# A change to a kernel

A Trainium2 kernel in Tile. Each change is traced through the code before it is run; then its result is given, and at the end why.

## The inputs

From the reference program:

~~~python
D_MODEL = 1024
BATCH = 1
SEQ = 1024
DEPTH = 2
PLE_DIM = 256
MIX_WIDTH = D_MODEL
N_GROUPS_MIX = 4
GROUP_WIDTH = MIX_WIDTH // N_GROUPS_MIX
BLOCK = 128
MLA_HEADS = 4
MLA_Q_RANK = 256
MLA_KV_RANK = 128
MLA_NOPE = 64
MLA_ROPE = 32
MLA_V = GROUP_WIDTH // MLA_HEADS
ROPE_THETA = 10000.0
HY_WIDTH = GROUP_WIDTH
HY_ORDER = 2
HY_EMB = 33
HY_BANDS = (HY_EMB - 1) // 2
HY_FILTER_HIDDEN = 64
HY_FAST_DECAY = 0.3
HY_SLOW_DECAY = 1.5
HY_TARGET = 1e-2
SWA_HEADS = 4
SWA_KV_HEADS = 2
SWA_HEAD_DIM = GROUP_WIDTH // SWA_HEADS
SWA_WINDOW = 128
SSD_D_INNER = GROUP_WIDTH
SSD_HEAD_DIM = 64
SSD_HEADS = SSD_D_INNER // SSD_HEAD_DIM
SSD_GROUPS = 2
SSD_STATE = 128
SSD_CHUNK = BLOCK
D_FF = 2816
SHORT_CONV = 3
LN_EPS = 1e-5
RMS_EPS = 1e-6
NEG_INF = -1e30
ALPHA = (2.0 * DEPTH) ** 0.25
BETA = (8.0 * DEPTH) ** -0.25
IN_WIDTH = sum(IN_SPLITS)
IN_OFFSETS = [int(v) for v in np.cumsum(IN_SPLITS)[:-1]]
kernel_name = "hybrid_parallel_group_encoder"
~~~

The reference program's inputs, by name, type and shape:

~~~text
x: float32 [1, 1024, 1024]
p: float32 [2, 1, 1024, 256]
emb_ln_g: float32 [1024]
emb_ln_b: float32 [1024]
w_in: float32 [2, 1024, 2728]
mla_q_norm: float32 [2, 256]
mla_kv_norm: float32 [2, 128]
mla_w_uq: float32 [2, 256, 384]
mla_w_ukv: float32 [2, 128, 512]
hy_conv_w: float32 [2, 3, 768]
hy_conv_b: float32 [2, 768]
hy_f_w1: float32 [2, 33, 64]
hy_f_b1: float32 [2, 64]
hy_f_freq: float32 [2, 64]
hy_f_w2: float32 [2, 64, 64]
hy_f_b2: float32 [2, 64]
hy_f_w3: float32 [2, 64, 1024]
hy_bias: float32 [2, 2, 256]
swa_sink: float32 [2, 4]
ssd_conv_w: float32 [2, 3, 768]
ssd_conv_b: float32 [2, 768]
ssd_dt_bias: float32 [2, 2, 4]
ssd_a_log: float32 [2, 2, 4]
ssd_d: float32 [2, 2, 4]
mix_norm_g: float32 [2, 1024]
w_out: float32 [2, 1024, 1024]
ln1_g: float32 [2, 1024]
ln1_b: float32 [2, 1024]
ffn_w_gate: float32 [2, 1024, 2816]
ffn_w_up: float32 [2, 1024, 2816]
ffn_conv_w: float32 [2, 3, 2816]
ffn_conv_b: float32 [2, 2816]
ffn_w_down: float32 [2, 2816, 1024]
ln2_g: float32 [2, 1024]
ln2_b: float32 [2, 1024]
ple_w_proj: float32 [2, 256, 1024]
ple_w_gate: float32 [2, 1024, 1024]
ple_b_gate: float32 [2, 1024]
ln3_g: float32 [2, 1024]
ln3_b: float32 [2, 1024]
~~~

## The kernel

This version passes the check below. Parts that the changes do not touch are left out, as marked.

~~~python
import math
from contextlib import ExitStack, contextmanager
import numpy as np
import concourse.bass as bass
import concourse.tile as tile
from concourse import mybir
from concourse._compat import with_exitstack
F32 = mybir.dt.float32
F32R = mybir.dt.float32r
AF = mybir.ActivationFunctionType
ALU = mybir.AluOpType
AX = mybir.AxisListType
PSUM = bass.MemoryType.PSUM
DRAM = bass.MemoryType.DRAM
RIGHT = "right"
L, T, D, FF = 2, 1024, 1024, 2816
NF = FF // 128
ALPHA = (2.0 * L) ** 0.25
LN_EPS, RMS_EPS = 1e-5, 1e-6
SQ2 = math.sqrt(2.0)
GAMMA = {1: 0.0, 2: SQ2, 3: -SQ2}
CHUNKS = ((0, 2), (2, 4), (4, 7), (7, 10), (10, 13), (13, 16), (16, 19), (19, 22))
C_HYC, C_SSDC, C_FFC, C_GQ, C_GKV, C_MIX, C_D, C_MLP, C_SINK, C_DTB, C_ALOG = (
    0, 24, 48, 136, 138, 139, 147, 151, 154, 158, 166)
NPP = 174
T_CQ, T_CKV, T_HY, T_SQ, T_SK, T_SV, T_Z, T_X, T_B, T_C = 0, 2, 3, 9, 11, 12, 13, 15, 17, 19
NT_IN = 21
def r(ap):
    return ap.bitcast(F32)
def interleave(*flows):
    live = [[g, 0, n] for g, n in flows]
    while live:
        f = min(live, key=lambda f: f[1] / f[2])
        try:
            next(f[0])
            f[1] += 1
        except StopIteration:
            live.remove(f)
def stagger(items):
    items, live = iter(items), []
    while True:
        new = next(items, None)
        if new is not None:
            live.append(new)
        if not live:
            return
        for g in list(live):
            if next(g, live) is live:
                live.remove(g)
        yield
def run(flow):
    for _ in flow:
        pass
class Trunk:
    def __init__(self, ctx, tc, t):
        self.ctx, self.tc, self.nc, self.t = ctx, tc, tc.nc, t
    def pool(self, st, name, bufs=1, **kw):
        return st.enter_context(self.tc.tile_pool(name=name, bufs=bufs, **({} if "space" in kw else {"reuse_waits": "tile"}), **kw))
    @contextmanager
    def in_order(self, *engines):
        traced = self.nc.cur_bb.bb.instructions
        last = traced[-1]
        yield
        start = next(k for k in reversed(range(len(traced))) if traced[k] is last) + 1
        prev = {}
        for i in traced[start:]:
            if i.engine in engines:
                if i.engine in prev:
                    self.tc.add_manual_dep(i, prev[i.engine], mybir.DependencyInfo(
                        mybir.DependencyClass.NoSync, mybir.DependencyReason.DATA), reason="in_order")
                prev[i.engine] = i.name
    def act(self, out, in_, func=AF.Copy, **kw):
        self.nc.scalar.activation(out, in_, func, **kw)
    def tt(self, out, a, b, op, eng=None):
        (eng or self.nc.vector).tensor_tensor(out, a, b, op=op)
    def stt(self, out, a, s, b, op0, op1):
        self.nc.vector.scalar_tensor_tensor(out, a, s, b, op0=op0, op1=op1)
    def split(self, hi, lo, src, eng=None):
        self.act(hi, src)
        self.tt(lo, src, r(hi), ALU.subtract, eng)
    def mm(self, out, terms):
        n = len(terms)
        for i, (a, b) in enumerate(terms):
            ins = self.nc.tensor.matmul(out, a, b, start=i == 0, stop=i == n - 1)
        return ins.ins
    @staticmethod
    def p3(ahi, alo, bhi, blo):
        return [(ahi, bhi), (ahi, blo), (alo, bhi)]
    def one(self, dt=F32):
        return self.ps1.tile([128, 512], dt, name="ps", tag="ps")
    def two(self):
        return self.ps2.tile([128, 1024], F32, name="pp", tag="pp")
    def load_w(self, src, shape, pool=None, tag="whl", eng=None, bufs=None):
        nc = self.nc
        raw = self.wp.tile(shape, F32, name="wraw", tag="wraw", bufs=2)
        nc.sync.dma_start(raw, src)
        pool = pool or self.wp
        kw = {"bufs": 4} if pool is self.wp else {"bufs": bufs} if bufs else {}
        hi = pool.tile(shape, F32R, name="wh", tag=tag, **kw)
        lo = pool.tile(shape, F32R, name="wl", tag=tag, **kw)
        self.split(hi, lo, raw, eng or nc.gpsimd)
        return hi, lo
    def new_x(self):
        ts = [[[self.xp.tile([128, 4, 512], F32R, name="x", tag="X") for _ in range(2)] for _ in range(2)] for _ in range(2)]
        return tuple([[ts[hf][kg][i] for hf in range(2)] for kg in range(2)] for i in range(2))
    @staticmethod
    def xcol(x, k, c0, n):
        return x[k // 4][c0 // 512][:, k % 4, c0 % 512:c0 % 512 + n]
# ... lines 109 to 121 left out
    def to_x_after(self, x, H, t0, t1, ins, pair=False):
        with self.tc.issue_after(ins):
            for i in range(t0, t1):
                self.to_x(x, H[i], i, pair)
    def load_ln(self, pool, g, b):
        gt = pool.tile([128, D], F32, name="lng", tag="lng", bufs=1)
        bt = pool.tile([128, D], F32, name="lnb", tag="lnb", bufs=1)
        self.nc.sync.dma_start(gt, g.to_broadcast([128, D]))
        self.nc.sync.dma_start(bt, b.to_broadcast([128, D]))
        return gt, bt
    def layer_norm(self, h, gb, eps=None, first=None):
# ... lines 133 to 135 left out
        mv = self.sm.tile([128, 2], F32, name="mv")
        nc.vector.bn_aggr(mv, st)
        nb = self.sm.tile([128, 1], F32, name="nb")
        nc.vector.tensor_scalar(nb, mv[:, 0:1], -1.0, None, op0=ALU.mult)
        rs = self.sm.tile([128, 1], F32, name="rs")
        nc.gpsimd.tensor_tensor(rs, mv[:, 1:2], self.eps_ln if eps is None else eps, op=ALU.add)
        nc.gpsimd.tensor_tensor(rs, rs, self.mhalf, op=ALU.pow)
        nc.gpsimd.tensor_tensor(nb, nb, rs, op=ALU.mult)
        def scale():
            self.act(h, h, AF.Identity, scale=rs, bias=nb)
        def affine(fast=False, halves=False):
            if not halves:
                self.tt(h, h, gb[0], ALU.mult)
            for hf in range(2):
                cs = slice(hf * 512, (hf + 1) * 512)
                eng = nc.vector if hf and fast else nc.gpsimd
                if halves:
                    self.tt(h[:, cs], h[:, cs], gb[0][:, cs], ALU.mult, eng)
                self.tt(h[:, cs], h[:, cs], gb[1][:, cs], ALU.add, eng)
        return scale, affine
    def ln_half(self, h, i, st=None):
        if st is None:
            st = self.sm.tile([128, 2, 6], F32, name="st")
        self.nc.vector.bn_stats(st[:, i, :], h[:, i * 512:(i + 1) * 512])
        return st
    def constants(self):
        nc, t = self.nc, self.t
        cp = self.pool(self.ctx, "cst")
        self.ident = cp.tile([128, 128], F32, name="ident")
        nc.sync.dma_start(self.ident, t["c_ident"])
        self.tri = cp.tile([128, 2, 128], F32, name="tri")
        nc.sync.dma_start(self.tri, t["c_tri"])
        self.mask = cp.tile([128, 2, 128], F32R, name="mask")
        nc.gpsimd.dma_start(self.mask, t["c_mask"])
        self.identr = cp.tile([128, 128], F32R, name="identr")
        nc.gpsimd.dma_start(self.identr, t["c_ident"])
        one = cp.tile([128, 1], F32, name="ones")
        nc.vector.memset(one, 1.0)
        self.ones = one.to_broadcast([128, 128])
        self.rope = cp.tile([128, 2, 8, 2, 16], F32, name="rope")
        nc.sync.dma_start(self.rope, t["c_rope"])
        self.eps_ln = cp.tile([128, 1], F32, name="eps_ln")
        nc.vector.memset(self.eps_ln, LN_EPS)
        self.eps_ln1 = cp.tile([128, 1], F32, name="eps_ln1")
        nc.vector.memset(self.eps_ln1, LN_EPS / ALPHA ** 2)
        self.zero = cp.tile([128, 1], F32, name="zero")
        nc.vector.memset(self.zero, 0.0)
        self.mhalf = cp.tile([128, 1], F32, name="mhalf")
        nc.vector.memset(self.mhalf, -0.5)
        self.pp = []
        for l in range(L):
            p = cp.tile([128, NPP], F32, name=f"pp{l}")
            nc.sync.dma_start(p, t["pp"][l])
            self.pp.append(p)
    def build(self):
# ... lines 191 to 198 left out
        self.khat = [[self.dram.tile([128, 3 if q == 0 else 2, 512], F32, name=f"khat{l}_{q}")
# ... lines 200 to 213 left out
    def embed(self, mu):
        self.hres = self.dram.tile([T, D], F32, name="hres0")
        x = self.new_x()
        with ExitStack() as st:
            hp = self.pool(st, "hp0", 8)
            hs = []
            for tt in range(8):
                hs.append(hp.tile([128, D], F32, name="h", tag="h"))
# ... lines 222 to 234 left out
    def sin_of(self, fp, out, pre):
        nc = self.nc
        k = fp.tile([64, T], F32, name="k")
        nc.vector.tensor_scalar(k, pre, 1.0 / (2 * math.pi), 12582912.0, op0=ALU.mult, op1=ALU.add)
        nc.vector.tensor_scalar(k, k, 12582912.0, None, op0=ALU.subtract)
        c1 = 6.28125
        c2 = float(np.float32(np.round((2 * math.pi - c1) * 2 ** 21) / 2 ** 21))
        c3 = 2 * math.pi - c1 - c2
        for c in (c1, c2, c3):
            self.stt(pre, k, -c, pre, ALU.mult, ALU.add)
        nc.vector.tensor_scalar(pre, pre, 3.1415925, -3.1415925, op0=ALU.min, op1=ALU.max)
        self.act(out, pre, AF.Sin)
    def filters(self, l):
        nc, t, pp = self.nc, self.t, self.pp[l]
        with ExitStack() as st:
            f1 = self.pool(st, f"f1_{l}")
            s = f1.tile([128, T], F32R, name="s")
            sr = f1.tile([128, T], F32R, name="sr")
            w3h = f1.tile([128, T], F32R, name="w3h")
            w3l = f1.tile([128, T], F32R, name="w3l")
            with ExitStack() as s0:
                f0 = self.pool(s0, f"f0_{l}")
                feat = f0.tile([33, T], F32, name="feat")
                nc.sync.dma_start(feat, t["c_feat"])
                w1 = f0.tile([33, 64], F32, name="w1")
                nc.sync.dma_start(w1, t["hy_f_w1"][l])
                w2 = f0.tile([64, 64], F32, name="w2")
                nc.sync.dma_start(w2, t["hy_f_w2"][l])
                w3 = f0.tile([128, T], F32, name="w3")
# ... lines 264 to 267 left out
                for i, w in enumerate((w1, w2)):
                    pre = f0.tile([64, T], F32, name="pre")
# ... lines 270 to 274 left out
                    hn = f0.tile([64, T], F32, name=f"hn{i}")
# ... lines 276 to 288 left out
            for n in range(2):
                cn = slice(n * 256, (n + 1) * 256)
                bias = f2.tile([1, 256], F32, name="bias")
                nc.sync.dma_start(bias, t["hy_bias"][l, :, cn])
                km = fk.tile([128, 8, 256], F32, name="km")
                kp = fk.tile([128, 8, 256], F32, name="kp")
                for tt in range(8):
                    cs = slice(tt * 128, (tt + 1) * 128)
                    dec = f2.tile([128, 2, 256], F32, name="dec")
                    nc.sync.dma_start(dec, t["c_decay"][tt])
                    hk = f2.tile([128, 2, 256], F32, name="hk")
# ... lines 300 to 310 left out
                for q, hi, lo in self.bruun(f2, fl(km), fl(kp), 256):
                    fm = self.load_f(f2, "c_fwd", q)
                    kt = f2.tile([128, 2, 256], F32, name="kt")
# ... lines 314 to 319 left out
                    if q == 0:
                        k2 = f2.tile([128, 256], F32, name="k2", bufs=1)
# ... lines 322 to 327 left out
    def load_f(self, pool, name, q):
        m = pool.tile([128, 2, 2, 256], F32R, name=name, tag=name)
        self.nc.gpsimd.dma_start(m, self.t[name][q])
        return m[:, 0], m[:, 1]
    def bruun(self, pool, zm, zp, C):
        nc = self.nc
        def B(a, i, n):
            return a[:, i * C:(i + n) * C]
        for kind in range(4):
            w = pool.tile([128, 4 * C], F32, name="l1", tag="l1")
            if kind < 2:
                self.tt(w, B(zm, 0, 4), B(zm, 4, 4), ALU.subtract if kind else ALU.add, nc.gpsimd if kind else nc.vector)
            else:
                sg = SQ2 if kind == 2 else -SQ2
                if kind == 2:
                    t0 = pool.tile([128, 2 * C], F32, name="t0", tag="l1a", bufs=1)
                    t1 = pool.tile([128, 2 * C], F32, name="t1", tag="l1b", bufs=1)
# ... lines 345 to 348 left out
            if kind:
                bt = math.sqrt(2.0 - GAMMA[kind])
                u0 = pool.tile([128, 2 * C], F32, name="u0", tag="l2t", bufs=1)
                self.tt(B(u0, 0, 1), B(w, 0, 1), B(w, 2, 1), ALU.subtract)
                self.stt(B(u0, 1, 1), B(w, 3, 1), 1.0 - GAMMA[kind], B(w, 1, 1), ALU.mult, ALU.add)
            for s in range(2):
                v = pool.tile([128, 2 * C], F32, name="v", tag="l2")
# ... lines 356 to 361 left out
                hi = pool.tile([128, 2 * C], F32R, name="rh", tag="rh")
                lo = pool.tile([128, 2 * C], F32R, name="rl", tag="rl")
                self.split(hi, lo, v, nc.vector if s else nc.gpsimd)
                yield 2 * kind + s, hi, lo
    def conv_fft(self, l, n, pool, z, feature_major, out):
        nc = self.nc
        cn = slice(n * 256, (n + 1) * 256)
        def B(a, i, k):
            return a[:, :, i * 128:(i + k) * 128] if feature_major else a[:, i * 256:(i + k) * 256]
        def new(nb, name, **kw):
            if feature_major:
                return pool.tile([128, 2, nb * 128], F32, name=name, **kw)
            return pool.tile([128, nb * 256], F32, name=name, **kw)
        def spectrum(q, hi, lo):
            fm = self.load_f(pool, "c_fwd", q)
            kt = pool.tile([128, 2, 256], F32, name="kt")
# ... lines 378 to 384 left out
            a = pool.tile([128, 2, 256], F32, name="pa")
            b = pool.tile([128, 2, 256], F32, name="pb", bufs=1)
            if q == 0:
                k2 = pool.tile([128, 256], F32, name="k2", bufs=1)
# ... lines 389 to 391 left out
            else:
                self.tt(a, zv, kt[:, 0:1, :].to_broadcast([128, 2, 256]), ALU.mult)
            self.tt(b, zv, kt[:, 1:2, :].to_broadcast([128, 2, 256]), ALU.mult)
            self.tt(a[:, 0, :], a[:, 0, :], b[:, 1, :], ALU.subtract)
            self.tt(a[:, 1, :], a[:, 1, :], b[:, 0, :], ALU.add)
            ph = pool.tile([128, 2, 256], F32R, name="ph")
            pl = pool.tile([128, 2, 256], F32R, name="pl")
# ... lines 399 to 402 left out
        def inverse(q, ph, pl):
# ... lines 404 to 423 left out
            else:
# ... lines 425 to 428 left out
                self.tt(d, first, ov, ALU.subtract)
                self.stt(B(w, 0, 1), B(d, 1, 1), -1.0 / bt, B(s, 0, 1), ALU.mult, ALU.add)
                self.stt(B(w, 1, 1), B(d, 0, 1), -(1.0 - GAMMA[kind]) / bt, B(s, 1, 1), ALU.mult, ALU.add)
                self.act(B(w, 2, 1), B(d, 1, 1), scale=-1.0 / bt)
                self.act(B(w, 3, 1), B(d, 0, 1), scale=1.0 / bt)
            polys.append(w)
            if kind == 1:
                p, qq = polys
# ... lines 437 to 441 left out
            elif kind == 3:
                p, qq = polys[2:]
                ym = st["ym"]
                for i, (src, c) in enumerate(((2, -1 / SQ2), (0, -1 / SQ2), (2, -1 / SQ2), (0, 1 / SQ2))):
                    if i == 0:
                        self.tt(B(p, 2, 2), B(p, 2, 2), B(qq, 2, 2), ALU.subtract)
                        self.tt(B(ym, 0, 2), B(ym, 0, 2), B(qq, 0, 2), ALU.add, nc.gpsimd)
                        self.tt(B(ym, 2, 2), B(ym, 2, 2), B(qq, 2, 2), ALU.add, nc.gpsimd)
                        self.tt(B(p, 0, 2), B(p, 0, 2), B(qq, 0, 2), ALU.subtract)
                    self.stt(B(ym, 2 * i, 2), B(p, src, 2), c, B(ym, 2 * i, 2), ALU.mult, ALU.add)
        ahead = None
        for q, hi, lo in self.bruun(pool, z, z, 256):
# ... lines 454 to 460 left out
    def in_start(self, l, tile_i):
        if tile_i is None:
            raw = self.wp.tile([128, 8, 64], F32, name="wraw", tag="wraw", bufs=2)
            self.nc.sync.dma_start(raw, self.t["w_krdt"][l])
            w = self.wp.tile([128, 8, 2, 64], F32R, name="wh", tag="whl", bufs=4)
            self.split(w[:, :, 0], w[:, :, 1], raw, self.nc.gpsimd)
        else:
            w = self.load_w(self.t["w_in"][l, tile_i], [128, 8, 128])
        return w, self.two()
    def in_half(self, x, w, ps, hf):
        c0 = hf * 512
        if not isinstance(w, tuple):
            return self.hl_products(ps[:, c0:c0 + 512], [(w[:, k], self.xcol(x[0], k, c0, 512), self.xcol(x[1], k, c0, 512))
                                                         for k in range(8)])
        return self.mm(ps[:, c0:c0 + 512], [t for k in range(8) for t in self.p3(
            w[0][:, k, :], w[1][:, k, :], self.xcol(x[0], k, c0, 512), self.xcol(x[1], k, c0, 512))])
    def in_proj(self, l, x, tile_i):
        w, ps = self.in_start(l, tile_i)
        for hf in range(2):
            self.in_half(x, w, ps, hf)
            if hf == 0:
                yield
        return ps
    def conv3(self, out, ps, cw):
        self.act(out, ps, AF.Identity, scale=cw[:, 1:2], bias=cw[:, 3:4])
        self.stt(out[:, 1:T], ps[:, 0:T - 1], cw[:, 0:1], out[:, 1:T], ALU.mult, ALU.add)
        self.stt(out[:, 0:T - 1], ps[:, 1:T], cw[:, 2:3], out[:, 0:T - 1], ALU.mult, ALU.add)
    def mixers(self, l, x, mu, late, st0):
        nc, t, pp, tc = self.nc, self.t, self.pp[l], self.tc
        dr = lambda n, s: self.dram.tile(s, F32, name=f"{n}{l}")
        yd = [dr(f"y{g}", [128, 2, T]) for g in range(4)]
        x2d, zd = dr("x2", [128, 2, T]), dr("z", [128, 2, T])
        qd, kd, vd, cd = dr("sq", [128, 2, T]), dr("sk", [128, T]), dr("sv", [128, T]), dr("cq", [128, 3, T])
        xbc = [dr(n, [128, 2, T]) for n in ("xs", "bs", "cs")]
        res, sw = {}, ExitStack()
        ss = self.sm.tile([128, 4, 8], F32, name="ss")
        def scalars(su, ps):
            kd40 = self.wp.tile([40, T], F32, name="wraw", tag="wraw", bufs=2)
            self.act(kd40, ps[64:104])
            self.tt(kd40, kd40, ps[0:40], ALU.add)
            pt = self.one()
            ptv = pt[:, 0:320].rearrange("p (a b) -> p a b", b=40)
            for k in range(8):
                nc.tensor.transpose(ptv[:, k, :], kd40[:, k * 128:(k + 1) * 128], self.ident[0:40, 0:40])
            kr = mu.tile([128, 8, 32], F32, name="kr")
            krt = su.tile([128, 8, 32], F32, name="krt")
            v4 = lambda a: a.rearrange("p a (b c) -> p a b c", b=2)
            self.tt(v4(kr), v4(ptv[:, :, 0:32]), self.rope[:, 0], ALU.mult)
            self.tt(v4(krt), v4(ptv[:, :, 0:32])[:, :, ::-1, :], self.rope[:, 1], ALU.mult)
            self.tt(kr, kr, krt, ALU.add)
            res["kr"] = kr
            res["scal"] = self.ssd_scalars(l, su, ptv[:, :, 32:40])
        def plain(pr, ti, dst=None, func=AF.Copy):
            ps = yield from self.in_proj(l, x, ti)
            cv = pr.tile([128, T], F32, name="cv")
            self.act(cv, ps, func)
            if dst is not None:
                nc.sync.dma_start(dst, cv)
            return cv
        def rank_norm(pr, cvs, k0):
            n = len(cvs)
            for hf in range(2):
                cs = slice(hf * 512, (hf + 1) * 512)
                sq = pr.tile([128, 512], F32, name="csq", bufs=1)
                self.act(sq, cvs[0][:, cs], AF.Square)
                if n == 2:
                    s1 = self.one()
                    self.act(s1, cvs[1][:, cs], AF.Square)
                    self.tt(sq, sq, s1, ALU.add)
                rs = self.inv_rms(sq, 128 * n)
                for j, cv in enumerate(cvs):
                    k = C_GQ + k0 + j
                    self.stt(cv[:, cs], cv[:, cs], pp[:, k:k + 1], rs, ALU.mult, ALU.mult)
            for j, cv in enumerate(cvs):
                nc.sync.dma_start(cd[:, k0 + j], cv)
        def proj(pr, su, head, v, x1):
            scalars(su, head[0][1])
            yield
            def conv(ti, c0, ps=None, silu=False):
                if ps is None:
                    ps = yield from self.in_proj(l, x, ti)
                cv = pr.tile([128, T], F32, name="cv")
                self.conv3(cv, ps, pp[:, c0:c0 + 4])
                if silu:
                    self.act(cv, cv, AF.Silu)
                return cv
            def ssd_in(i, ps=None):
                cv = yield from conv(T_X + i, C_SSDC + 4 * i, ps, True)
                nc.sync.dma_start(xbc[i // 2][:, i % 2], cv)
            def turn(cv, i):
                dst = (v, x1)[i // 2]
                for hf in range(2):
                    pt = self.one()
                    for j in range(4):
                        c0 = (hf * 4 + j) * 128
                        nc.tensor.transpose(pt[:, j * 128:(j + 1) * 128], cv[:, c0:c0 + 128], self.ident)
                    self.act(dst[:, hf * 4:hf * 4 + 4, (i % 2) * 128:(i % 2) * 128 + 128],
                             pt.rearrange("p (j c) -> p j c", j=4))
            yield from ssd_in(0, head[1][1])
            yield
            for i in range(6):
                cv = yield from conv(T_HY + i, C_HYC + 4 * i)
                if i >= 4:
                    nc.sync.dma_start(x2d[:, i - 4, :], cv)
                else:
                    turn(cv, i)
                yield
            for i in range(1, 6):
                yield from ssd_in(i)
                yield
            yield from plain(pr, T_SV, vd)
            yield
            yield from plain(pr, T_SK, kd)
            yield
            for i in range(2):
                yield from plain(pr, T_SQ + i, qd[:, i])
                yield
            ckv = yield from plain(pr, T_CKV)
            yield
            rank_norm(pr, [ckv], 2)
            cq = [(yield from plain(pr, T_CQ))]
            yield
            cq.append((yield from plain(pr, T_CQ + 1)))
            yield
            rank_norm(pr, cq, 0)
            for i in range(2):
                yield from plain(pr, T_Z + i, zd[:, i], AF.Silu)
                yield
        def hyena(st, v, x1):
            yield from self.filters(l)
            hy = self.pool(st, f"hy{l}", 2)
            flat = lambda a: a.rearrange("p a c -> p (a c)")
            o = {}
            yield from self.conv_fft(l, 0, hy, flat(v), False, o)
            for i in range(4):
                cs = slice(i * 512, (i + 1) * 512)
                self.tt(flat(v)[:, cs], o["y"][:, cs], flat(x1)[:, cs], ALU.mult, nc.gpsimd if i % 2 else nc.vector)
            x2 = hu.tile([128, 2, T], F32, name="x2", tag="x1")
            nc.sync.dma_start(x2, x2d)
            for _ in range(3):
                yield
            yield from self.conv_fft(l, 1, hy, flat(v), True, o)
            for hf in range(2):
                cs = slice(hf * 512, (hf + 1) * 512)
                self.tt(x2[:, :, cs], x2[:, :, cs], o["y"][:, :, cs], ALU.mult, nc.gpsimd if hf else nc.vector)
                nc.sync.dma_start(yd[1][:, :, cs], x2[:, :, cs])
                yield
        su = None
        with ExitStack() as ssu:
            with ExitStack() as st:
# ... lines 611 to 617 left out
                hu = self.pool(st, f"hu{l}")
                pr = self.pool(st, f"pr{l}", 2)
                v = hu.tile([128, 8, 256], F32, name="v")
                x1 = hu.tile([128, 8, 256], F32, name="x1")
                interleave((hyena(st, v, x1), 27 + 8 + 3 + 8 + 2), (proj(pr, su, head, v, x1), 42))
            m1 = self.pool(st0, f"m1_{l}")
            w2 = self.pool(sw, f"w2_{l}", 2, side=RIGHT)
            att = {}
            with ExitStack() as st:
                mc = self.pool(st, f"mc{l}", 2)
                interleave((self.ssd(l, st, res["scal"], xbc, zd, yd[3]), 44), (self.swa(l, w2, yd[2], qd, kd, vd), 32),
                           (self.mla_keys(l, mc, m1, att, cd, res["kr"]), 50))
            sw.close()
        rows, ahead = {}, {}
        def out_ahead():
            for _ in range(28):
                yield
            rows[1] = self.out_weights(l, 1, self.wp)
            for hf in range(2):
                ahead[hf] = y = self.wp.tile([128, 2, 512], F32, name="wraw", tag="wraw", bufs=2)
                nc.sync.dma_start(y, yd[1][:, :, hf * 512:(hf + 1) * 512])
                yield
                sq = m2.tile([128, 2, 512], F32, name="sq", bufs=1)
                sums = self.squares(ss, 1, hf, [y[:, j] for j in range(2)], [sq[:, j] for j in range(2)])
                yield
                sums()
        with ExitStack() as sa:
            m2 = self.pool(sa, f"m2_{l}", 2)
            interleave((self.mla(l, m2, att, yd[0]), 40), (out_ahead(), 36))
        return yd, ss, rows, ahead
    def token_sums(self, sq):
        ps = self.one()[:, 0:4]
        for j in range(4):
            self.nc.tensor.matmul(ps[:, j:j + 1], sq[:, j * 128:(j + 1) * 128], self.ones[:, 0:1], start=True, stop=True)
        return ps
    def inv_rms(self, sq, n):
        nc = self.nc
        m = self.sm.tile([128, 4], F32, name="ms")
        nc.vector.tensor_scalar(m, self.token_sums(sq), 1.0 / n, RMS_EPS, op0=ALU.mult, op1=ALU.add)
        nc.gpsimd.tensor_tensor(m, m, self.mhalf.to_broadcast([128, 4]), op=ALU.pow)
        pb = self.one()
        for j in range(4):
            nc.tensor.matmul(pb[:, j * 128:(j + 1) * 128], m[:, j:j + 1].to_broadcast([128, 128]), self.ident, start=True, stop=True)
        return pb
    def squares(self, ss, g, hf, y, sq):
        for j in range(2):
            self.act(sq[j], y[j], AF.Square)
        self.tt(sq[0], sq[0], sq[1], ALU.add, self.nc.gpsimd)
        return lambda: self.nc.vector.tensor_copy(ss[:, g, hf * 4:hf * 4 + 4], self.token_sums(sq[0]))
    def ssd_scalars(self, l, mu, dtr):
        nc, pp = self.nc, self.pp[l]
        new = lambda n: mu.tile([128, 8, 8], F32, name=n)
        bc = lambda c: pp[:, c:c + 8].unsqueeze(1).to_broadcast([128, 8, 8])
        xx, e, z, z2, dt, A = (new(n) for n in ("s_x", "s_e", "s_z", "s_z2", "s_dt", "s_A"))
        self.tt(xx, dtr, bc(C_DTB), ALU.add)
# ... lines 673 to 682 left out
        self.tt(dt, dt, z, ALU.mult)
        self.stt(dt, xx, 0.0, dt, ALU.max, ALU.add)
        ea = mu.tile([128, 8], F32, name="s_ea")
        self.act(ea, pp[:, C_ALOG:C_ALOG + 8], AF.Exp)
        self.stt(A, dt, -1.0, ea.unsqueeze(1).to_broadcast([128, 8, 8]), ALU.mult, ALU.mult)
        acs, w, dec = new("s_acs"), new("s_w"), new("s_dec")
        ps = self.one()
        pv = ps[:, 0:128].rearrange("p (i c j) -> p i c j", i=2, c=8)
        for d in range(2):
            nc.tensor.matmul(pv[:, 0, :, d * 4:d * 4 + 4], self.tri[:, d, :], A[:, :, d * 4:d * 4 + 4], start=True, stop=True)
        nc.tensor.matmul(pv[:, 1], self.ones, A, start=True, stop=True)
        self.act(acs, pv[:, 0])
        self.tt(w, pv[:, 1], acs, ALU.subtract)
# ... lines 696 to 698 left out
        dsum = mu.tile([128, 2], F32, name="dsum")
# ... lines 700 to 704 left out
    def ssd(self, l, ss, scal, xbc, zd, yd):
# ... lines 706 to 708 left out
        for j in range(3):
            pair = self.xp.tile([128, 2, T], F32, name="xbc", tag="X")
            for g in range(2):
                nc.sync.dma_start(pair[:, g], xbc[j][:, g])
                res[j, g] = pair[:, g]
        s2 = self.pool(ss, f"sq{l}", 2)
        prev, xt = [], []
        for g in range(2):
            prev.append(self.xp.tile([128, 8, 2, 128], F32, name="prev", tag="X"))
            xt.append(self.xp.tile([128, 2, 8, 128], F32R, name="xt", tag="X"))
# ... lines 719 to 721 left out
        def jv(a, c, g, n):
            return a[:, c, :].rearrange("p (d h) -> p d h", d=2)[:, :, 2 * g:2 * g + 2].unsqueeze(3).to_broadcast([128, 2, 2, n])
        def states(c, g):
            cs = slice(c * 128, (c + 1) * 128)
            xT, BT = res[0, g], res[1, g]
            pt = self.one()
            nc.tensor.transpose(pt[:, 0:128], xT[:, cs], self.ident)
            nc.tensor.transpose(pt[:, 128:256], BT[:, cs], self.ident)
            yield
            bt = [s2.tile([128, 128], F32R, name=f"bt{i}", bufs=3) for i in range(2)]
# ... lines 732 to 735 left out
            xd = s2.tile([128, 2, 2, 64], F32, name="xd")
            xv = pt[:, 0:128].rearrange("p (h d) -> p h d", h=2).unsqueeze(1)
            self.tt(xd, xv.to_broadcast([128, 2, 2, 64]), jv(w, c, g, 64), ALU.mult)
            yield
            xh = [s2.tile([128, 256], F32R, name=f"xd{i}") for i in range(2)]
# ... lines 741 to 747 left out
            for h in range(2):
                hs = slice(h * 64, h * 64 + 64)
                if c < 7:
                    self.stt(prev[g][:, c + 1, 0, hs], prev[g][:, c, 0, hs], dec[:, c, g * 2 + h:g * 2 + h + 1], ps[:, hs],
                             ALU.mult, ALU.add)
            if c == 7:
                back(g)
        def back(g):
            for c in range(7, 0, -1):
                for h in range(2):
                    j = 4 + g * 2 + h
                    hs = slice(h * 64, h * 64 + 64)
                    self.stt(prev[g][:, c - 1, 1, hs], prev[g][:, c, 1, hs], dec[:, c, j:j + 1], prev[g][:, c - 1, 1, hs],
                             ALU.mult, ALU.add)
        def output(c, g):
            cs = slice(c * 128, (c + 1) * 128)
            bh = [s2.tile([128, 128], F32R, name=f"bh{i}", bufs=3) for i in range(2)]
            ch = [s2.tile([128, 128], F32R, name=f"ch{i}", bufs=3) for i in range(2)]
# ... lines 766 to 769 left out
            Lm = s2.tile([128, 2, 2, 128], F32, name="Lm", bufs=3)
            for d in range(2):
                for h in range(2):
                    j = d * 4 + g * 2 + h
                    nc.tensor.matmul(bv[:, d, h, :], self.identr, self.mask[:, d, :], start=True, stop=False)
                    nc.tensor.matmul(bv[:, d, h, :], A[:, c, j:j + 1].to_broadcast([128, 128]), self.tri[:, d, :],
                                     start=False, stop=True)
            yield
            for d in range(2):
# ... lines 779 to 781 left out
            ph = [s2.tile([128, 256], F32R, name=f"pr{i}") for i in range(2)]
# ... lines 783 to 789 left out
            wt = s2.tile([128, 2, 128], F32, name="wt")
            self.tt(wt, Lm[:, 0], Lm[:, 1], ALU.add)
            yield
            yo = s2.tile([128, 2, 2, 64], F32, name="yo")
# ... lines 794 to 798 left out
            wh = [s2.tile([128, 256], F32R, name=f"wt{i}") for i in range(2)]
# ... lines 800 to 803 left out
            yt = s2.tile([128, 128], F32, name="yt")
# ... lines 805 to 815 left out
        yield from stagger(f(c, g) for f, c, g in items)
        for g in range(2):
            nc.sync.dma_start(res[2, g], zd[:, g, :])
            x = self.wp.tile([128, T], F32, name="wraw", tag="wraw", bufs=2)
# ... lines 820 to 823 left out
        for hf in range(2):
# ... lines 825 to 828 left out
    def hl_products(self, out, terms):
        n = len(terms)
        order = [(i, j) for i in range(n) for j in range(2)]
        order[-2:] = order[:-3:-1]
        for k, (i, j) in enumerate(order):
            v = terms[i][0]
            ins = self.nc.tensor.matmul(out[0:64] if j else out, v[:, 0, :] if j else v.rearrange("p i d -> p (i d)"), terms[i][1 + j],
                                        start=k == 0, stop=k == 2 * n - 1)
        return ins.ins
    def mla_keys(self, l, mc, m1, att, cd, kr):
        nc, t = self.nc, self.t
        V = att["V"] = m1.tile([128, 8, 4, 2, 64], F32R, name="V")
# ... lines 841 to 843 left out
        raw = self.wp.tile([128, T], F32, name="wraw", tag="wraw", bufs=2)
        nc.sync.dma_start(raw, cd[:, 2])
        ck = [self.wp.tile([128, T], F32R, name="ck", tag="whl", bufs=4) for i in range(2)]
        self.split(ck[0], ck[1], raw, nc.gpsimd)
        yield
        kT = att["kT"] = [[self.xp.tile([128, 2, T], F32R, name="kT", tag="X") for _ in range(2)] for _ in range(2)]
        def key(tt):
# ... lines 851 to 855 left out
            ks = mc.tile([128, 4, 96], F32, name="ks")
# ... lines 857 to 867 left out
        yield from stagger(key(tt) for tt in range(8))
        att["wq"] = self.load_w(t["mla_w_uq"][l].rearrange("(k p) m -> p k m", p=128), [128, 2, 384])
        att["cq"] = []
        for k in range(2):
            raw = self.wp.tile([128, T], F32, name="wraw", tag="wraw", bufs=2)
            nc.sync.dma_start(raw, cd[:, k])
            att["cq"].append(raw)
    def mla(self, l, m2, att, yd):
        nc = self.nc
        cq, V, kT, wq = (att[k] for k in ("cq", "V", "kT", "wq"))
        v4 = lambda a: a.rearrange("p a (b c) -> p a b c", b=2)
        cn = [m2.tile([128, 2, T], F32R, name=f"cn{i}", bufs=1) for i in range(2)]
# ... lines 880 to 883 left out
        def query(tt):
# ... lines 885 to 889 left out
            qs = m2.tile([128, 4, 96], F32, name="qs")
            qt = m2.tile([128, 4, 32], F32, name="qt", bufs=1)
# ... lines 892 to 901 left out
            qts[tt] = [m2.tile([96, 512], F32R, name=f"qT{i}", bufs=3) for i in range(2)]
            self.split(*qts[tt], pt[0:96])
        yield from stagger(query(tt) for tt in range(2))
        sc = 96.0 ** -0.5
        def scores(u):
# ... lines 907 to 913 left out
            mx = m2.tile([128, 1], F32, name="mx", bufs=4)
            nc.vector.reduce_max(mx, s, axis=AX.X)
            nc.vector.tensor_scalar(mx, mx, -sc, None, op0=ALU.mult)
            P = m2.tile([128, T], F32, name="P", bufs=2)
            sm = m2.tile([128, 1], F32, name="smr", bufs=4)
# ... lines 919 to 922 left out
        PT = {}
        def probs(u, P):
            qp, h, jj = u
            if jj == 0:
                PT[qp, h] = [self.xp.tile([128, 8, 256], F32R, name="PT", tag="X") for _ in range(2)]
            o = slice(jj * 128, (jj + 1) * 128)
            hi, lo = PT[qp, h]
            for kh in range(2):
                pt = self.one()
                for j in range(4):
                    c0 = (kh * 4 + j) * 128
                    nc.tensor.transpose(pt[:, j * 128:(j + 1) * 128], P[:, c0:c0 + 128], self.ident)
                self.split(hi[:, kh * 4:kh * 4 + 4, o], lo[:, kh * 4:kh * 4 + 4, o], pt.rearrange("p (j q) -> p j q", j=4))
        def values(u):
            qp, h, _ = u
            hi, lo = PT.pop((qp, h))
            po = self.one()
            self.hl_products(po[:, 0:256], [(V[:, k, h], hi[:, k, :], lo[:, k, :]) for k in range(8)])
            yt = m2.tile([64, 256], F32, name="yt")
            self.act(yt, po[64:128, 0:256])
            self.tt(yt, yt, po[0:64, 0:256], ALU.add)
            nc.sync.dma_start(yd[(h % 2) * 64:(h % 2) * 64 + 64, h // 2, qp * 256:(qp + 1) * 256], yt)
        units = [(qp, h, jj) for qp in range(4) for h in range(4) for jj in range(2)]
        Ps, ahead = {}, iter(())
        N = len(units)
# ... lines 948 to 959 left out
    def swa(self, l, w2, yd, qd, kd, vd):
        nc, t, pp = self.nc, self.t, self.pp[l]
        V = w2.tile([128, 8, 2, 2, 64], F32R, name="sV", bufs=1)
        load = lambda src: self.wp.tile([128, T], F32, name="wraw", tag="wraw", bufs=2)
        raw = load(vd)
        nc.sync.dma_start(raw, vd)
        for hf in range(2):
# ... lines 967 to 972 left out
        for kv in range(2):
            ab = w2.tile([128, 2, 384], F32, name="ab", bufs=1)
            nc.sync.dma_start(ab, t["c_alibi"][:, 2 * kv:2 * kv + 2, :])
            Q = [w2.tile([128, T], F32R, name=f"Q{h}", bufs=1) for h in range(2)]
            KH = w2.tile([128, T], F32R, name="KH", bufs=1)
            KL = w2.tile([128, T], F32R, name="KL", bufs=1)
# ... lines 979 to 990 left out
            def block(n):
# ... lines 992 to 995 left out
                mx = w2.tile([128, 2], F32, name="wmx", bufs=3)
                sm = w2.tile([128, 2], F32, name="wsm", bufs=3)
                es = w2.tile([128, 2], F32, name="wes", bufs=3)
# ... lines 999 to 1004 left out
                for h in range(2):
                    s = w2.tile([128, 384], F32, name="ws", tag=f"ws{h}", bufs=3)[:, 0:nk * 128]
# ... lines 1007 to 1019 left out
                dg = w2.tile([128, 2, 128], F32, name="wdg")
# ... lines 1021 to 1023 left out
                PT = [w2.tile([128, 3, 256], F32R, name=f"wpt{i}") for i in range(2)]
# ... lines 1025 to 1035 left out
                yt = w2.tile([64, 2, 128], F32, name="wyt")
# ... lines 1037 to 1042 left out
    def out_weights(self, l, g, pool):
        out = []
        for k in (2 * g, 2 * g + 1):
            raw = self.wp.tile([128, D], F32, name="wraw", tag="wraw", bufs=2)
            self.nc.sync.dma_start(raw, self.t["w_out"][l, k * 128:(k + 1) * 128, :])
            kw = {"tag": "whl", "bufs": 4} if pool is self.wp else {"tag": "wo"}
            hl = [pool.tile([128, D], F32R, name="wo", **kw) for _ in range(2)]
            gain = self.pp[l][:, C_MIX + k:C_MIX + k + 1]
            self.act(hl[0], raw, scale=gain)
            self.stt(hl[1], raw, gain, r(hl[0]), ALU.mult, ALU.subtract)
            out.append(hl)
        return out
    def out_proj(self, l, st, yd, ss, w, ahead):
        nc, t = self.nc, self.t
        hp = self.pool(st, f"hp{l}", 8, side=RIGHT)
        with ExitStack() as so:
# ... lines 1059 to 1062 left out
            rs = self.sm.tile([128, 4, 8], F32, name="rsg")
            def features(yn, g, hf, y=None):
                summed = y is not None
                if not summed:
                    y = rp.tile([128, 2, 512], F32, name="y")
                    nc.sync.dma_start(y, yd[g][:, :, hf * 512:(hf + 1) * 512])
                k = 2 * (g // 2)
                self.split(yn[0][hf][:, k:k + 2], yn[1][hf][:, k:k + 2], y)
                if not summed:
                    sq = sp.tile([128, 2, 512], F32, name="sq", bufs=4)
                    return self.squares(ss, g, hf, [y[:, j] for j in range(2)], [sq[:, j] for j in range(2)])
            def scales(g):
                nc.vector.tensor_scalar(rs[:, g, :], ss[:, g, :], ALPHA ** 2 / 256, ALPHA ** 2 * RMS_EPS, op0=ALU.mult, op1=ALU.add)
                nc.gpsimd.tensor_tensor(rs[:, g, :], rs[:, g, :], self.mhalf.to_broadcast([128, 8]), op=ALU.pow)
            def product(tt, g, yn):
                ts = slice((tt % 4) * 128, (tt % 4) * 128 + 128)
                for oh in range(2):
# ... lines 1080 to 1086 left out
                    else:
                        tmp = sp.tile([128, 512], F32, name="tmp")
# ... lines 1089 to 1091 left out
            def new():
                ts = [self.xp.tile([128, 4, 512], F32R, name="yn", tag="X") for _ in range(4)]
                return ts[0::2], ts[1::2]
# ... lines 1095 to 1097 left out
            H = {tt: hp.tile([128, D], F32, name="H", tag="H") for tt in (0, 4, 1, 5, 2, 6, 3, 7)}
# ... lines 1099 to 1121 left out
            x = [[self.xp.tile([128, 4, 512], F32R, name="x", tag="X") for _ in range(2)] for _ in range(2)]
            hmid = self.dram.tile([T, D], F32, name=f"hmid{l}")
            E = mybir.EngineType
            with self.in_order(E.DVE, E.Activation, E.Pool):
                pend = None
                def normed(tt, *last):
                    pend[1](*last)
                    nc.sync.dma_start(hmid[tt * 128:(tt + 1) * 128, :], H[tt])
# ... lines 1130 to 1143 left out
    def blocks(self, todo, j):
        sl = slice(j * 128, (j + 1) * 128)
        for h, ps, _ in todo:
            for k in range(4):
                self.nc.tensor.transpose(ps[:, k * 128:(k + 1) * 128], h[:, k * 128:(k + 1) * 128], self.ident)
        v = [ps.rearrange("p (k t) -> p k t", k=4) for _, ps, _ in todo]
        for i, (_, _, hl) in enumerate(todo):
            self.act(hl[0][:, :, sl], v[i])
        for i, (_, _, hl) in enumerate(todo):
            self.tt(hl[1][:, :, sl], v[i], r(hl[0][:, :, sl]), ALU.subtract)
    def rest(self, l, st, H, hp, hmid, x):
        nc, t = self.nc, self.t
        last = l == L - 1
        fd = self.dram.tile([NF, 128, T], F32, name=f"f{l}")
        self.gate_up(l, H, hp, x, fd)
        H = [hp.tile([128, D], F32, name="H", tag="H") for _ in range(8)]
# ... lines 1160 to 1165 left out
        def end2(tt):
            pend.append(self.layer_norm(H[tt], gb))
            if tt:
                pend[tt - 1][0]()
                pend[tt - 1][1]()
            if tt >= 3:
                self.to_x(x2, H[tt - 3], tt - 3, True)
            if tt == 7:
                pend[7][0]()
                pend[7][1](True)
                self.to_x(x2, H[5], 5, True)
        ed = self.dram.tile([128, 8, D], F32, name=f"ple{l}")
# ... lines 1178 to 1180 left out
        if not last:
            x3 = self.new_x()
            self.hres = self.dram.tile([T, D], F32, name=f"hres{l + 1}")
        ends = []
        def late2(i):
            self.to_x(x2, H[6 + i], 6 + i, True)
        pend3 = []
        def norm3(tt, part):
            pend3[tt][part](*[tt == 7] * part)
            if part:
                nc.sync.dma_start((t["out"] if last else self.hres)[tt * 128:(tt + 1) * 128, :], H[tt])
        def end3(tt, ins, first):
            ends.append(ins)
            pend3.append(self.layer_norm(H[tt], gb3, None, first))
            if not last and tt >= 4:
                self.to_x_after(x3, H, tt - 4, tt - 3, ends[3], True)
            if tt:
                norm3(tt - 1, 0)
                norm3(tt - 1, 1)
            if tt == 7:
                norm3(7, 0)
                norm3(7, 1)
# ... lines 1203 to 1206 left out
        def late3(ins):
            self.to_x_after(x3, H, 4, 8, ins)
            st.close()
        return x3, late3
    def gate_up(self, l, H, hp, x, fd):
        nc, t, pp = self.nc, self.t, self.pp[l]
        add, sub = ALU.add, ALU.subtract
        with ExitStack() as st:
            xq = self.pool(st, f"xq{l}", 6)
            fu = self.pool(st, f"fu{l}", 4)
            small = lambda: fu.tile([128, 512], F32, name="v", tag="v")
            big = lambda: fu.tile([128, T], F32, name="g", tag="g", bufs=2)
            B = {"11": x[0], "21": x[1]}
            def load(n, f):
                w = self.wp.tile([128, 1024], F32, name="wraw", tag="wraw", bufs=2)
                nc.sync.dma_start(w.rearrange("p (k m) -> p k m", k=8), t[n][l, f])
                return w[:, 0:512], w[:, 512:1024]
            def part(src, pool, tag, eng=None):
                w = pool.tile([128, 2, 512], F32R, name="w2", tag=tag, **({"bufs": 4} if pool is self.wp else {}))
                self.split(w[:, 0], w[:, 1], src, eng or nc.gpsimd)
                return w
            def product(w, b):
                ps = self.one()
                wh, wl = [w[:, i].rearrange("p (k m) -> p k m", k=4) for i in range(2)]
                self.mm(ps, [z for k in range(4) for z in self.p3(wh[:, k], wl[:, k], b[0][:, k], b[1][:, k])])
                return ps
            def first(w1, w2):
                v1, c11 = small(), fu.tile([128, 512], F32, name="u", tag="u")
                self.act(v1, product(part(w1, self.wp, "whl"), B["11"]))
                def second():
                    self.tt(c11, product(a12, B["21"]), v1, add)
                    return c11
                a12 = part(w2, self.wp, "whl")
                return v1, second
            def feature(f, last, start=None):
# ... lines 1242 to 1244 left out
                s1 = fu.tile([128, 512], F32, name="s", tag="s", bufs=1)
# ... lines 1246 to 1267 left out
                c12 = fu.tile([128, 512], F32, name="u", tag="u")
                self.tt(c12, product(w4, B["22"]), u4, add)
                return f, g, c11, c12
            def gated(f, g, *cc):
                tg = big()
                self.conv3(tg, g, pp[:, C_FFC + 4 * f:C_FFC + 4 * f + 4])
                self.act(tg, tg, AF.Silu)
                for hf, c in enumerate(cc):
                    cs = slice(hf * 512, (hf + 1) * 512)
                    self.tt(c, c, tg[:, cs], ALU.mult, nc.gpsimd if hf else nc.vector)
                    nc.sync.dma_start(fd[f][:, cs], c)
# ... lines 1279 to 1282 left out
            for n in ("22", "t1", "t2", "t3", "t4"):
                B[n] = [xq.tile([128, 4, 512], F32R, name="xq", tag="q") if n in ("t2", "t3", "t4") else
                        self.xp.tile([128, 4, 512], F32R, name="x", tag="X") for _ in range(2)]
# ... lines 1286 to 1302 left out
    def down(self, l, fd, H, end, ed):
        nc, t, pp = self.nc, self.t, self.pp[l]
        with ExitStack() as st:
# ... lines 1306 to 1310 left out
                def part(ps, tt, oh, i0, i1):
                    ts, os_ = slice(tt * 128, (tt + 1) * 128), slice(oh * 512, (oh + 1) * 512)
                    terms = [z for i in range(i0, i1) for z in self.p3(
                        ff[i][0][:, ts], ff[i][1][:, ts], dn[i][0][:, os_], dn[i][1][:, os_])]
                    for i, (u, v) in enumerate(terms):
                        nc.tensor.matmul(ps, u, v, start=i0 == 0 and i == 0, stop=i1 == len(ff) and i == len(terms) - 1)
# ... lines 1317 to 1334 left out
            for ch, (f0, f1) in enumerate(CHUNKS):
                ff, dn = [], []
                for f in range(f0, f1):
                    raw = self.wp.tile([128, T], F32, name="wraw", tag="wraw", bufs=2)
                    nc.sync.dma_start(raw, fd[f])
                    hl = self.xp.tile([128, 2, T], F32R, name="F", tag="X")
# ... lines 1341 to 1346 left out
    def ple_proj(self, l, pool, big, ed):
        nc, t = self.nc, self.t
        wq = [self.load_w(t["ple_w_proj"][l, k * 128:(k + 1) * 128, :], [128, D]) for k in range(2)]
        def prepare(tt):
            pr = pool.tile([128, 256], F32, name="pr")
            nc.sync.dma_start(pr, t["p"][l, tt * 128:(tt + 1) * 128, :])
            pt = self.one()
            for k in range(2):
                nc.tensor.transpose(pt[:, k * 128:(k + 1) * 128], pr[:, k * 128:(k + 1) * 128], self.ident)
            pT = [pool.tile([128, 256], F32R, name=f"pT{i}") for i in range(2)]
            self.split(*pT, pt[:, 0:256])
            return pT
        new = prepare(0)
        for tt in range(8):
# ... lines 1361 to 1363 left out
            e = big.tile([128, D], F32, name="tg")
# ... lines 1365 to 1372 left out
    def ple(self, l, x, H, ed, late, end):
        nc, t = self.nc, self.t
        xh, xl = x
        with ExitStack() as st:
            p2 = self.pool(st, f"p2{l}", 2)
            wp = self.pool(st, f"pw{l}", 11)
            bg = p2.tile([128, D], F32, name="bg", bufs=1)
            E = mybir.EngineType
            nc.sync.dma_start(bg, t["ple_b_gate"][l].to_broadcast([128, D]))
            for oh in range(2):
# ... lines 1383 to 1388 left out
                with self.in_order(*[E.DVE, E.Activation, E.Pool][:3 * oh]):
                    for tt in range(8):
                        e = p2.tile([128, 512], F32, name="e2")
# ... lines 1392 to 1397 left out
                        sg = p2.tile([128, 512], F32, name="sg")
# ... lines 1399 to 1407 left out
def trunk_kernel(ctx, tc, t):
    Trunk(ctx, tc, t).build()
# ... lines 1410 to 1451 left out
    def parts(ms):
        a = np.stack(ms).reshape(8, 2, 128, 256).transpose(0, 2, 1, 3)
        a = np.ascontiguousarray(a).astype(np.float32)
        hi = ((a.view(np.uint32) + np.uint32(0x800)) & np.uint32(0xFFFFF000)).view(np.float32)
        return np.ascontiguousarray(np.stack([hi, a - hi], 2))
    c["c_fwd"], c["c_inv"] = parts(fw), parts(iv)
    return c
def _layout(a):
    f = np.float32
    A = {k: np.asarray(v) for k, v in a.items()}
# ... lines 1462 to 1478 left out
    pp = np.zeros((L, 128, NPP), f)
    def conv(c0, w, b, n):
        k = np.concatenate([w, b[:, None, :]], 1)
        pp[:, :, c0:c0 + 4 * n] = k.reshape(L, 4, n, 128).transpose(0, 3, 2, 1).reshape(L, 128, 4 * n)
# ... lines 1483 to 1496 left out
def kernel(**inputs):
# ... lines 1498 to 1501 left out
    for name, a in {**_layout(inputs), **_constants()}.items():
        a = np.ascontiguousarray(a)
        arrays[f"in_{name}_dram"] = a
        aps[name] = nc.dram_tensor(f"in_{name}_dram", a.shape, mybir.dt.from_np(a.dtype), kind="ExternalInput").ap()
    aps["out"] = nc.dram_tensor("out_0_dram", (T, D), F32, kind="ExternalOutput").ap()
# ... lines 1507 to 1511 left out
~~~

## The check

Each version is built for the chip and then run in the instruction-level simulator with its race detector on. The run must end, and the outputs must be finite and agree with the reference within bounds. A version can fail by a data race, a semaphore race, a deadlock, NaN or inf, wrong values, a read of memory that it has not written, or a refusal by the build. The simulator fills memory that was never written with NaN and refuses most reads of bytes that still belong to an earlier tile. Tile gives a tile its slot at its first write; tiles of one tag take their slots in the order in which the code first writes them, while other ready work may be reordered; a deadlock over slots is found when the kernel is built.

## Change 1, to the kernel above

~~~diff
--- before.py
+++ after.py
@@ -517,8 +517,17 @@
             if dst is not None:
                 nc.sync.dma_start(dst, cv)
             return cv
+        def beside(other, flow):
+            while True:
+                try:
+                    next(flow)
+                except StopIteration as end:
+                    return end.value
+                next(other, None)
+                yield
         def rank_norm(pr, cvs, k0):
             n = len(cvs)
+            rs = []
             for hf in range(2):
                 cs = slice(hf * 512, (hf + 1) * 512)
                 sq = pr.tile([128, 512], F32, name="csq", bufs=1)
@@ -527,12 +536,16 @@
                     s1 = self.one()
                     self.act(s1, cvs[1][:, cs], AF.Square)
                     self.tt(sq, sq, s1, ALU.add)
-                rs = self.inv_rms(sq, 128 * n)
+                rs.append(self.inv_rms(sq, 128 * n))
+                yield
+            for hf in range(2):
+                cs = slice(hf * 512, (hf + 1) * 512)
+                pb = rs[hf]()
                 for j, cv in enumerate(cvs):
                     k = C_GQ + k0 + j
-                    self.stt(cv[:, cs], cv[:, cs], pp[:, k:k + 1], rs, ALU.mult, ALU.mult)
-            for j, cv in enumerate(cvs):
-                nc.sync.dma_start(cd[:, k0 + j], cv)
+                    self.stt(cv[:, cs], cv[:, cs], pp[:, k:k + 1], pb, ALU.mult, ALU.mult)
+                    nc.sync.dma_start(cd[:, k0 + j, cs], cv[:, cs])
+                yield
         def proj(pr, su, head, v, x1):
             scalars(su, head[0][1])
             yield
@@ -577,15 +590,17 @@
                 yield
             ckv = yield from plain(pr, T_CKV)
             yield
-            rank_norm(pr, [ckv], 2)
-            cq = [(yield from plain(pr, T_CQ))]
-            yield
-            cq.append((yield from plain(pr, T_CQ + 1)))
-            yield
-            rank_norm(pr, cq, 0)
+            norm = rank_norm(pr, [ckv], 2)
+            next(norm)
             for i in range(2):
-                yield from plain(pr, T_Z + i, zd[:, i], AF.Silu)
-                yield
+                yield from beside(norm, plain(pr, T_Z + i, zd[:, i], AF.Silu))
+                yield
+                next(norm, None)
+            cq = []
+            for i in range(2):
+                cq.append((yield from plain(pr, T_CQ + i)))
+                yield
+            yield from rank_norm(pr, cq, 0)
         def hyena(st, v, x1):
             yield from self.filters(l)
             hy = self.pool(st, f"hy{l}", 2)
@@ -655,10 +670,12 @@
         m = self.sm.tile([128, 4], F32, name="ms")
         nc.vector.tensor_scalar(m, self.token_sums(sq), 1.0 / n, RMS_EPS, op0=ALU.mult, op1=ALU.add)
         nc.gpsimd.tensor_tensor(m, m, self.mhalf.to_broadcast([128, 4]), op=ALU.pow)
-        pb = self.one()
-        for j in range(4):
-            nc.tensor.matmul(pb[:, j * 128:(j + 1) * 128], m[:, j:j + 1].to_broadcast([128, 128]), self.ident, start=True, stop=True)
-        return pb
+        def spread():
+            pb = self.one()
+            for j in range(4):
+                nc.tensor.matmul(pb[:, j * 128:(j + 1) * 128], m[:, j:j + 1].to_broadcast([128, 128]), self.ident, start=True, stop=True)
+            return pb
+        return spread
     def squares(self, ss, g, hf, y, sq):
         for j in range(2):
             self.act(sq[j], y[j], AF.Square)
~~~

### Trace

1. Hunks in order.
 - `beside(other, flow)`: a new generator that drives `flow`, calling `next(other, None)` once after each yield of `flow`. It touches no memory.
 - `rank_norm`, first loop: `rs` becomes a list of closures with a yield per half. It touches `csq` (pool `pr`, bufs=1), `s1` (PSUM tag `ps`) and `ms` (pool `sm`).
 - `rank_norm`, second loop: calls the closure, scales `cv`, stores a 512-column half to `cd[:, k0 + j, cs]`, and yields.
 - `proj` tail: the order changes from CKV, norm, CQ0, CQ1, norm, Z0, Z1 to CKV, Z0 and Z1 interleaved with the norm, CQ0, CQ1, norm. It touches tag `cv` of `pr` (2 slots), `zd` and `cd`.
 - `inv_rms`: returns `spread`, so the `pb` tile and its four matmuls come later.

2. Generator mechanics, run by hand. `norm = rank_norm(pr, [ckv], 2)` runs nothing. `next(norm)` does half 0: `csq` is written by Square of `ckv[:, 0:512]`, `inv_rms` appends closure 0, then it yields.
 Z0: `next(flow)` starts `plain`, whose `in_proj` does half 0 and yields; `next(other, None)` then does norm half 1 and appends closure 1; `beside` yields. The next `next(flow)` does half 1 of the product, writes `cv`, stores `zd[:, 0]` and raises StopIteration; `beside` returns. `proj` yields, then `next(norm, None)` enters the second loop at hf=0: spread, scale, store, yield.
 Z1: `next(flow)` does half 0, then `next(other, None)` does hf=1: spread, scale, store, yield. `next(flow)` finishes Z1. `next(norm, None)` finds the end and returns None. The norm is complete and no part is skipped.

3. Do three live `cv` tiles meet two slots? First writes of the tag: ckv in slot A, Z0 in slot B, Z1 next. If the slot of Z1 is A, it needs every access of ckv released. The last accesses of ckv are the hf=1 `stt` and its DMA into `cd[:, 2, 512:1024]`, both traced in step 2 before the `self.act(cv, ps, func)` of Z1. They depend on `pb`, `ms`, `csq` and ckv itself, none of which needs the slot of Z1. Then CQ0 and CQ1 take the two slots as the last accesses of ckv and the stores of Z0 and Z1 free them. The last norm holds both and allocates no `cv`. Before CKV, SQ0 and SQ1 have each issued their store. There is no cycle.

4. Are two `ms` tiles held at once, and does `sm` have the slots? Half 0's `m` is written, half 1's `m` is written, and only then does `rs[0]()` read the first. That needs at least 2 slots of tag `ms`. The pool's line is left out. Its depth is bounded by printed code: `end2(tt)` first calls `layer_norm(H[tt])`, whose `rs` and `nb` are `self.sm.tile([128, 1], ...)` with no `bufs` argument, and only then `pend[tt - 1][0]()`, which reads the previous `rs` and `nb`. So the pool's default is at least 2 in a version that builds. `ms` likewise carries no `bufs`. The second rank norm writes its first `ms` after both spreads of the first norm were traced, so at most two are ever live.

5. Does a closure capture the wrong `m`? `m` is a local of each `inv_rms` call and is never rebound, so `rs[0]` and `rs[1]` keep separate tiles. `pb = rs[hf]()` pairs half hf with columns `cs` recomputed for that hf.

6. `csq` has one slot. Half 0's tile is written by Square, summed for n == 2, and read by `token_sums(sq)` inside `inv_rms`, before half 1's Square. The closure reads only `m`, not `sq`. The slot is free in order.

7. PSUM. `token_sums` takes a `ps` tile and the `tensor_scalar` into `m` drains it at once. `pb` is taken, four matmuls fill 512 fp32 (one bank), `stt` reads it for one or two `cv` tiles, and only then does the yield come. No `ps` tile is held over a yield by the norm, so peak use of tag `ps` is not raised. Only the `pp` tile of `in_proj` spans the yield, as its own `yield` between halves already allows. Could a norm matmul with start=True disturb the open product? Half 0 of the product is already a closed group (`stop=i == n - 1`), half 1 has not begun, and the norm's tiles are other banks, since two live tiles never share one. The has_written clearing stated in the Trainium skill's PSUM page, "PSUM — Partial Sum Buffer", reaches only the bank written.

8. Operands. `stt(cv, cv, pp column, pb)` has one PSUM tensor input, an SBUF tensor and an SBUF scalar, all starting at partition 0. The spread multiplies `m[:, j:j+1].to_broadcast` by `self.ident`, both F32 in SBUF. GpSimd touches only `m` and `mhalf`, in SBUF. Nothing new is illegal.

9. Ordering of the half stores. The DMA of `cv[:, 0:512]` reads columns that the hf=1 `stt` does not write. Is hf=0's `stt` overwriting columns still being read? The Squares of hf=0 precede it in trace, and Tile orders write after read. Readers of `cd` (`cd[:, 2]` and `cd[:, k]`) are traced later in `mla_keys` and `mla_keys`' tail; both halves of each row are written: row 2 by the first norm, rows 0 and 1 by the second. Tile's DRAM tracking orders those reads behind both stores. Each half lies at its own columns, so no element is left unwritten.

10. `zd` is written earlier than before; its reader `ssd` comes after the stack closes. `x`, the input, is still live through CQ, since the moved projections are inside the same interleave.

11. Interleave counts. The old `proj` yields 1 + 1 + 12 + 10 + 4 + 4 + 2 + 4 + 4 = 42. Now CKV gives 34 in all, Z0 and Z1 add 4, CQ0 and CQ1 add 4, the final norm adds 4: 46. The declared 42 is only a weight in `f[1] / f[2]`; the flow is removed on StopIteration alone. Steps up to 34 keep their positions, so `v`, `x1` and `x2d` are written against `hyena` exactly where they were. If `hyena` ends first, `proj` runs on alone inside `st`, with `pr` still open.

12. Other callers. The only printed call of `inv_rms` is in `rank_norm`, and all printed calls of `rank_norm` are consumed as generators. The left-out parts of `ssd`, `mla` and others cannot be checked for a caller that expects a tile.

13. Weighing. The riskiest new access is Z1's write if it takes ckv's slot, closed by `next(other, None)` running norm hf=1 before `plain` reaches `self.act(cv, ps, func)`. The second is the pair of live `ms` tiles, closed by `end2`'s use of the same pool. No fault was found; the forecast is a run that ends with the same values.

Verdict before the run: it passes the check (chance of passing: 93 in 100).

### Result

The version passed the check.

## Why change 1 passed

A near version produced NaN or inf:

~~~text
NonfiniteError: cq0_408 has 65536 nan elements, 50%
~~~

From that version to this one:

~~~diff
--- before.py
+++ after.py
@@ -593,15 +593,13 @@
             norm = rank_norm(pr, [ckv], 2)
             next(norm)
-            cq = [(yield from beside(norm, plain(pr, T_CQ)))]
-            yield
-            next(norm)
-            cq.append((yield from plain(pr, T_CQ + 1)))
-            yield
-            norm = rank_norm(pr, cq, 0)
-            next(norm)
             for i in range(2):
                 yield from beside(norm, plain(pr, T_Z + i, zd[:, i], AF.Silu))
                 yield
                 next(norm, None)
+            cq = []
+            for i in range(2):
+                cq.append((yield from plain(pr, T_CQ + i)))
+                yield
+            yield from rank_norm(pr, cq, 0)
         def hyena(st, v, x1):
             yield from self.filters(l)
~~~

`rank_norm` now yields four times, so its caller must resume it until both `stt` and store passes have run. That is the easiest place to break. Here `next(norm)` runs half 0's sums. Z0's `beside` runs half 1's sums, and the loop's `next(norm, None)` scales and stores columns 0 to 511. Z1's `beside` scales and stores columns 512 to 1023, and the last `next(norm, None)` finds the end. The second norm runs whole under `yield from rank_norm(pr, cq, 0)`.

In the near version, the ckv norm got only three resumptions: `next(norm)`, one inside `beside(norm, plain(pr, T_CQ))`, and `next(norm)`. Then `norm = rank_norm(pr, cq, 0)` dropped the generator before its fourth part, so `cd[:, 2, 512:1024]` was never stored. The later `nc.sync.dma_start(raw, cd[:, 2])` reads 128 × 1024 elements, of which 128 × 512 = 65536 are unwritten. That matches the count and the 50% on `cq0_408`; the row is inferred from the code. The deciding rule is the generator control flow in the code; the NaN fill is the check's.

Z1's `cv` may reuse ckv's slot. The scaling of hf=1 is traced before `self.act(cv, ps, func)`, so that reuse has no later reader of ckv.

On a chip. No chip run of this version is shown, and a pass in the simulator leaves that open.

The trace in hindsight. Step 2 decided it: counting resumptions shows that no part of the ckv norm is skipped, and step 9 adds that each row of `cd` gets both halves. Recounted: 34 yields through CKV, then 4, 4 and 4 make 46 against 42. Step 4 goes too far when it says that two `ms` tiles live in trace order need 2 slots, and that `end2` proves them: Tile may run other ready work, such as the reader of the first tile, before the second tile's first write. The `sm` pool's line is left out; the clean build and run show only that the real depth suffices. Step 12 left unseen callers of `inv_rms` open, and the pass shows none that breaks. Step 13 ranked slot reuse first, although the near run shows the resumption count was the sharper risk.

To carry over. When a routine becomes a generator advanced by hand, count its yields against every `next` and `beside` resumption before the variable is rebound, and check that each half of its DRAM output is stored before the whole row is read.
